# A change to a kernel

A Trainium2 kernel in raw Bass. Each change is traced through the code before it is run; then its result is given, and at the end why.

## The inputs

From the reference program:

~~~python
D_MODEL = 1024
BATCH = 1
SEQ = 1024
DEPTH = 2
DEC_BATCH = 8
DEC_SEQ = 8
PAST_LEN = 4096
PAGE_SIZE = 128
HEAD_DIM = 64
GMLP_HEADS = 8
GMLP_WIDTH = GMLP_HEADS * HEAD_DIM
CHUNK = 128
ATTN_HEADS = 8
KV_HEADS = 2
GQA_GROUP = ATTN_HEADS // KV_HEADS
ATTN_WIDTH = ATTN_HEADS * HEAD_DIM
KV_WIDTH = KV_HEADS * HEAD_DIM
WINDOW = 128
ROPE_THETA = 10000.0
MIX_WIDTH = GMLP_WIDTH + ATTN_WIDTH
IN_WIDTH = 2 * GMLP_WIDTH + ATTN_WIDTH + 2 * KV_WIDTH
D_FF = 2816
CONV_WIDTH = 3
LN_EPS = 1e-5
DEEPNORM_ALPHA = (2.0 * DEPTH) ** 0.25
DEEPNORM_BETA = (8.0 * DEPTH) ** -0.25
NEG_INF = -1e30
kernel_name = "hybrid_gmlp_swa_sink_convffn_deepnorm_step"
_drawn_inputs = setup_inputs
def setup_inputs(seed: int = 0) -> dict:
    key = jax.random.key(seed)
    ks = jax.random.split(key, 24)
    def nrm(k, shape, scale):
        return jax.random.normal(k, shape, jnp.float32) * scale
    return {
        "x_prompt": nrm(ks[0], (BATCH, SEQ, D_MODEL), 1.0),
        "x_sample": nrm(ks[1], (DEC_BATCH, DEC_SEQ, D_MODEL), 1.0),
        "cache_swa_k": nrm(ks[2], (DEPTH, DEC_BATCH, WINDOW, KV_HEADS, HEAD_DIM), 1.0),
        "cache_swa_v": nrm(ks[3], (DEPTH, DEC_BATCH, WINDOW, KV_HEADS, HEAD_DIM), 1.0),
        "cache_conv": nrm(ks[4], (DEPTH, DEC_BATCH, CONV_WIDTH - 1, 2 * D_FF), 1.0),
        "w_in": nrm(ks[5], (DEPTH, D_MODEL, IN_WIDTH), D_MODEL ** -0.5),
        "gmlp_ln_g": 1.0 + nrm(ks[6], (DEPTH, GMLP_HEADS, HEAD_DIM), 0.02),
        "gmlp_ln_b": nrm(ks[7], (DEPTH, GMLP_HEADS, HEAD_DIM), 0.02),
        "w_spatial": nrm(ks[8], (DEPTH, GMLP_HEADS, CHUNK, CHUNK), 0.5 * CHUNK ** -0.5),
        "b_spatial": 1.0 + nrm(ks[9], (DEPTH, GMLP_HEADS, CHUNK), 0.02),
        "attn_sinks": nrm(ks[10], (DEPTH, ATTN_HEADS), 0.5),
        "w_out": nrm(ks[11], (DEPTH, MIX_WIDTH, D_MODEL), MIX_WIDTH ** -0.5 * DEEPNORM_BETA),
        "ln1_g": 1.0 + nrm(ks[12], (DEPTH, D_MODEL), 0.02),
        "ln1_b": nrm(ks[13], (DEPTH, D_MODEL), 0.02),
        "w_up": nrm(ks[14], (DEPTH, D_MODEL, 2 * D_FF), D_MODEL ** -0.5),
        "conv_w": nrm(ks[15], (DEPTH, CONV_WIDTH, 2 * D_FF), CONV_WIDTH ** -0.5),
        "conv_b": nrm(ks[16], (DEPTH, 2 * D_FF), 0.02),
        "w_down": nrm(ks[17], (DEPTH, D_FF, D_MODEL), D_FF ** -0.5 * DEEPNORM_BETA),
        "ln2_g": 1.0 + nrm(ks[18], (DEPTH, D_MODEL), 0.02),
        "ln2_b": nrm(ks[19], (DEPTH, D_MODEL), 0.02),
    }
def setup_inputs(seed=0):
    import zlib
    import numpy as np
    out = dict(_drawn_inputs(seed))
    spreads = {}
    factors = {'gmlp_ln_g': 2.733,
     'gmlp_ln_b': 2.867,
     'b_spatial': 8.0,
     'attn_sinks': 8.0,
     'conv_b': 6.132}
    for name, (base, spread) in spreads.items():
        noise = np.random.default_rng([zlib.crc32(name.encode()), seed]).standard_normal(out[name].shape)
        drawn = base * np.exp(spread * noise) if base else spread * noise
        out[name] = __import__('jax').numpy.asarray(drawn.astype(out[name].dtype))
    for name, factor in factors.items():
        out[name] = (out[name] * factor).astype(out[name].dtype)
    return out
~~~

## The kernel

This version passes the check below. Parts that the changes do not touch are left out, as marked.

~~~python
from contextlib import ExitStack
import numpy as np
import concourse.bass as bass
from concourse import mybir
F32 = mybir.dt.float32
F32R = mybir.dt.float32r
ACT = mybir.ActivationFunctionType
ALU = mybir.AluOpType
AX = mybir.AxisListType
P = 128
D, SEQ, DEPTH, DB, DS = 1024, 1024, 2, 8, 8
HD, HEADS, KV, WINDOW, PAST = 64, 8, 2, 128, 4096
DFF = 2816
NS = DB * DS
T = SEQ + NS
KD = D // P
HK = KD // 2
NB = SEQ // P
HT = SEQ // 2
HS = NS // 2
HW_ = HT + HS
CH = [(0, 384), (384, 768), (768, T)]
INT = 14
NZ = 10
FT = DFF // P
UPT = 2 * FT
ORDER = [0, 1, 2, 3, 4, 5, 10, 11, 12, 13, 6, 7, 8, 9]
T_ZV, T_K, T_V, T_ZU, T_Q = 0, 4, 5, 6, 10
MIX = 6
EPS = 1e-5
ALPHA = (2.0 * DEPTH) ** 0.25
SCALE = HD ** -0.5
NEG = -1e30
# ... lines 34 to 40 stand in the diff
G3 = [(0, 1, 2), (3, 4, 5), (6, 7, 8)]
KORD = [4, 5, 6, 7, 0, 1, 2, 3]
OUTU = len(G3) * KD
WIO = INT + OUTU
DNU = len(G3) * FT
C0 = HS - 2
SA = HS + SEQ
UW = SA + DB * (2 + DS)
CV = UW - 2 - C0
UWX = UW + 8
B_11, B_12, B_S2, B_S1, B_S3, B_22, B_S4 = range(7)
SPLIT = [B_11, B_12, B_S2, B_S1, B_22, B_S3, B_S4]
SUMS = [B_S1, B_S2, B_S4, B_S3]
def tokens(t):
    return P if t < NB else NS
def gm_at(n0, b, step):
    last = b == NB
    if step == 1:
        at = 1 if b == 0 else GM_V * (b - 1) + 5
    elif step == GM_V:
        at = GM_V * (b + 1) + (0 if last else 1)
    elif step <= 4 or last:
        at = GM_V * b + step
    else:
        at = GM_V * b + step + 1
    return n0 * GM_V + at
def slot_of(which, t):
    return t % 3 if which else CORD.index(t) % 3
def ln_n(l, which, t):
    return (2 * l + which) * NTOK + (t if which else CORD.index(t))
def c_n(l, t):
    return l * NTOK + CORD.index(t)
def on_pool(f, b):
    return f == 0 or b < 2
def lo_n(l, f, b):
    if f == 0:
        return l * (7 + 2 * (FT - 1)) + SPLIT.index(b) + 1
    if b < 2:
        return l * (7 + 2 * (FT - 1)) + 7 + 2 * (f - 1) + b + 1
    return l * 5 * (FT - 1) + 5 * (f - 1) + SPLIT.index(b) - 1
def parts(t):
    return 1 if t < HK else 3
def xo_n(l, t, part):
    last = C3[2]
    n = sum(parts(u) for u in CORD[:6])
    if t in last:
# ... lines 87 to 103 left out
def trunk(nc, x_prompt, x_sample, cache_k, cache_v, cache_conv, w_in, gmlp_g, gmlp_b, w_spatial,
# ... lines 105 to 108 left out
    with ctx:
# ... lines 110 to 153 left out
        assert h_off + INT * T * 4 <= end, (h_off + INT * T * 4, end)
# ... lines 155 to 169 left out
        hT = at("hT", [P, INT, T], h_off)
# ... lines 171 to 179 left out
        cosT = at("cosT", [P, T], a_off)
        sinT = at("sinT", [P, T], a_off + 4352)
# ... lines 182 to 184 left out
        swk = at("swk", [P, T], a_off + 8704)
# ... lines 186 to 199 left out
        mix = hT[:, MIX:MIX + KD, :]
# ... lines 201 to 221 left out
        ps = ctx.enter_context(nc.psum_tensor("ps", [P, 8, 512], F32))
        S = {}
        for n in ("id_landed const_landed x_landed0 x_landed1 x_landed2 x_landed3 x_tr x_hi x_lo par_landed cs_landed bd_landed bd_zero par_tr "
                  "par_ev wt_tr wt_ev wt_ok wa_landed0 wa_landed1 w_hi w_lo in_done in_ev zu_ev zu_gelu gated "
                  "g_dve g_pe g_act gv_out k_sw k_rot q_sw0 q_sw1 q_rot a_sm a_max a_m a_neg a_vr a_exp a_den a_rd a_nrm "
# ... lines 227 to 296 left out
        def _(sp):
# ... lines 298 to 324 left out
            def up_cols(l, f):
                s0 = (2 + 2 * f) % 4
                if f == 0:
                    sp.wait_ge(S["w_lo"], l * WIO + INT + OUTU - 2)
                elif f == 1:
                    sp.wait_ge(S["w_lo"], l * WIO + INT + OUTU)
# ... lines 331 to 409 left out
            def body(l):
# ... lines 411 to 439 left out
                sp.dma_start(cosT[:], c_cos).then_inc(S["cs_landed"], 16)
                sp.dma_start(sinT[:], c_sin).then_inc(S["cs_landed"], 16)
# ... lines 442 to 446 left out
                for qd in range(4):
                    o = 32 * (qd ^ 1)
                    sp.dma_start(swk[32 * qd:32 * qd + 32, :], hT[o:o + 32, T_K, :]).then_inc(S["k_sw"], 16)
                pair_in(l, 5)
                sp.wait_ge(S["g_dve"], gm_at(l * (NB + 1), NB, 9))
                sp.dma_start(o_gv[l].rearrange("b t h d -> (b t) (h d)"), cb[0:NS, :]).then_inc(S["gv_out"], 16)
                pair_in(l, 6)
                def swap_q(b):
                    if b >= 2:
                        sp.wait_ge(S["q_rot"], 3 * (l * NB + b - 2) + 3)
                    for qd in range(4):
                        o = 32 * (qd ^ 1)
                        sp.dma_start(swq[b % 2][32 * qd:32 * qd + 32, :, 0:tokens(b)],
                                     hT[o:o + 32, T_Q:T_Q + 4, rows_of(b)]).then_inc(S[f"q_sw{b % 2}"], 16)
# ... lines 461 to 550 left out
        def _(pool):
            pool.memset(zero2[:], 0.0)
            pool.memset(epsT[:], EPS).then_inc(S["pad_ok"], 1)
            def lo_in(l, j):
                slot = j % 4
                pool.wait_ge(S["w_hi"], l * WIO + j + 1)
                pool.tensor_tensor(wl[j % 2][:], wraw[slot // 2][:, :, 128 * (slot % 2):128 * (slot % 2) + 128],
                                   wh[j % 2][:].bitcast(F32), ALU.subtract).then_inc(S["w_lo"], 1)
            def lo_out(l, c):
                pool.wait_ge(S["w_hi"], l * WIO + INT + c + 1)
# ... lines 561 to 564 left out
            def rotate(l, b):
                n, p = l * NB + b, b % 2
                cols = slice(b * P, b * P + P)
                if b == 0:
                    pool.wait_ge(S["in_ev"], l * NZ + 10)
                    pool.wait_ge(S["cs_landed"], 32 * (l + 1))
                    pool.wait_ge(S["k_rot"], 3 * (l + 1))
                if b >= 2:
                    pool.wait_ge(S["pe_s"], 2 * (n - 2) + 2)
                pool.tensor_tensor(qr[p][:], hT[:, T_Q:T_Q + 4, cols], cosT[:, cols].unsqueeze(1).to_broadcast([P, 4, P]), ALU.mult)\
                    .then_inc(S["q_rot"], 1)
                pool.wait_ge(S[f"q_sw{p}"], (l * (5 - p) + b // 2 + 1) * 64)
                pool.tensor_tensor(swq[p][:], swq[p][:], sinT[:, cols].unsqueeze(1).to_broadcast([P, 4, P]), ALU.mult).then_inc(S["q_rot"], 1)
                pool.wait_ge(S["q_rot"], 3 * n + 2)
                pool.tensor_tensor(qr[p][:], qr[p][:], swq[p][:], ALU.add).then_inc(S["q_rot"], 1)
            def lo_up(l, f, b):
                pool.wait_ge(S["u_hi"], 7 * (l * FT + f) + SPLIT.index(b) + 1)
                pool.tensor_tensor(bl[b][:], block_of(f, b), bh[b][:].bitcast(F32), ALU.subtract).then_inc(S["u_lop"], 1)
            def sum_up(l, f, b):
                n = 4 * (l * FT + f)
                a11, a12, a21, a22 = (block_of(f, q) for q in (B_11, B_12, B_S1, B_22))
                if b == B_S1:
                    pool.wait_ge(S[f"wu_landed{f % 2}"], 32 * (l * (FT // 2) + f // 2 + 1))
                    pool.tensor_tensor(a21, a21, a22, ALU.add).then_inc(S["u_sum"], 1)
                elif b == B_S2:
                    pool.wait_ge(S["u_lop"], lo_n(l, f, B_11))
                    pool.wait_ge(S["u_sum"], n + 1)
                    pool.tensor_tensor(a11, a21, a11, ALU.subtract).then_inc(S["u_sum"], 1)
                elif b == B_S4:
                    pool.wait_ge(S["u_lop"], lo_n(l, f, B_12))
                    pool.wait_ge(S["u_sum"], n + 2)
                    pool.tensor_tensor(a12, a12, a11, ALU.subtract).then_inc(S["u_sum"], 1)
                else:
                    pool.wait_ge(S["u_lov" if f else "u_lop"], lo_n(l, f, B_22))
                    pool.tensor_tensor(a22, a22, a11, ALU.subtract).then_inc(S["u_sum"], 1)
            def residual(l, t):
                n = ln_n(l, 1, t)
                rz = rzd[t % 3][0:tokens(t), :]
                pool.wait_ge(S[f"rz_landed{t % 3}"], 16 * (6 * l + 3 + t // 3 + 1))
                pool.tensor_tensor(rz, rz, gain[0][0:tokens(t), :], ALU.mult).then_inc(S["xp1"], 1)
                pool.wait_ge(S["xp1"], l * NTOK + t + 1)
                pool.tensor_tensor(rz, rz, gain[1][0:tokens(t), :], ALU.add).then_inc(S["xp"], 1)
            def body(l):
                for j in range(2, 4):
                    lo_in(l, j)
                if l:
                    pool.wait_ge(S["d_done"], l * NTOK)
                pool.wait_ge(S["par_tr"], l + 1)
                pool.memset(BD[:], 0.0).then_inc(S["bd_zero"], 1)
                lo_in(l, 4)
                pool.wait_ge(S["wt_ev"], l + 1)
# ... lines 616 to 624 stand in the diff
                    rotate(l, b)
                lo_in(l, INT - 1)
                for b in range(5, 7):
                    rotate(l, b)
                lo_out(l, 0)
                rotate(l, NB - 1)
                for c in range(1, OUTU):
                    lo_out(l, c)
                lo_up(l, 0, B_11)
                lo_up(l, 0, B_12)
                for b in (B_S1, B_S2, B_S4):
                    sum_up(l, 0, b)
                for b in (B_S2, B_S1, B_22):
                    lo_up(l, 0, b)
                sum_up(l, 0, B_S3)
                lo_up(l, 0, B_S3)
                lo_up(l, 0, B_S4)
                for f in range(1, FT):
                    lo_up(l, f, B_11)
                    lo_up(l, f, B_12)
                    for b in SUMS:
                        sum_up(l, f, b)
                pool.wait_ge(S["gain_landed"], 64 * (l + 1))
                for t in range(NTOK):
                    residual(l, t)
                if l < DEPTH - 1:
                    lo_in(l + 1, 0)
                    lo_in(l + 1, 1)
            lo_in(0, 0)
            lo_in(0, 1)
            for l in range(DEPTH):
                body(l)
        @block.scalar
        def _(act):
            def hi_in(l, j):
                slot, n = j % 4, j // 2
                q = n % 2
                tot = [7, 6][q]
                mine = sum(4 if m in (3, 4) else 1 for m in range(q, n + 1, 2))
                act.wait_ge(S[f"wa_landed{q}"], 16 * (l * tot + mine))
                if j >= 2:
                    act.wait_ge(S["in_done"], l * 3 * INT + (5 if j == 2 else 3 * (j - 1)))
                elif l:
                    act.wait_ge(S["d_used"], used_d(l - 1, DNU - 4 + j)[1])
                act.activation(wh[j % 2][:], wraw[slot // 2][:, :, 128 * (slot % 2):128 * (slot % 2) + 128],
                               ACT.Copy).then_inc(S["w_hi"], 1)
            def hi_out(l, c):
                act.wait_ge(S[f"wc_landed{(c + 2) % 4}"], wc_count(l, c))
                if c < 2:
                    act.wait_ge(S["in_done"], l * 3 * INT + 39 + 3 * c)
                else:
                    act.wait_ge(S["w_lo"], l * WIO + INT + c - 1)
# ... lines 677 to 683 left out
            def m_hi(l, op):
                k0, k1, t0, t1 = M_OPS[op]
                if op == 0:
                    act.wait_ge(S["in_done"], (l + 1) * 3 * INT)
# ... lines 688 to 820 left out
            def body(l):
                def evac_in(p, c):
# ... lines 823 to 828 left out
                    act.wait_ge(S["in_done"], l * 3 * INT + (2 * c + p + 1 if p < 2 else 3 * p + c + 1))
                    e = act.activation(hT[:, t, a:b], ps[:, 3 * (p % 2) + c, 0:b - a], ACT.Gelu if t < 4 else ACT.Copy)
# ... lines 831 to 847 left out
                for b in range(NB + 1):
                    q = tokens(b)
                    n = l * (NB + 1) + b
                    act.wait_ge(S["g_dve"], gm_at(l * (NB + 1), b, 4))
                    act.activation(sq[0:q, :], cb[0:q, :], ACT.Square).then_inc(S["g_act"], 1)
                    act.wait_ge(S["g_dve"], gm_at(l * (NB + 1), b, 5))
                    act.activation(gst[0:q, 2, :], gst[0:q, 1, :], ACT.Sqrt, bias=epsT[0:q, 0:1], scale=1.0 / HD)\
                        .then_inc(S["g_act"], 1)
                    for u in (2 * b, 2 * b + 1):
                        evac_in(4 + u // 3, u % 3)
                def zu_evac(u):
                    z, (a, b) = u // 3, CH[u % 3]
                    act.wait_ge(S["in_done"], l * 3 * INT + 30 + u + 1)
                    act.activation(hT[:, T_ZU + z, a:b], ps[:, u % 2, 0:b - a], ACT.Copy).then_inc(S["zu_ev"], 1)
                    if u % 3 == 2:
                        if z < 2:
                            hi_in(l, 12 + z)
                        else:
                            hi_out(l, z - 2)
                def zu_gelu(pair):
                    act.wait_ge(S["zu_ev"], l * 12 + 6 * pair + 6)
                    zu = hT[:, T_ZU + 2 * pair:T_ZU + 2 * pair + 2, :]
                    act.activation(zu, zu, ACT.Gelu).then_inc(S["zu_gelu"], 1)
                zu_evac(0)
                zu_evac(1)
                act.wait_ge(S["gv_out"], 16 * (l + 1))
                def o_evac(b):
                    act.wait_ge(S["pe_pv"], l * NB + b + 1)
                    act.activation(hT[:, T_Q:T_Q + 4, b * P:b * P + P], ps[:, 6, :].rearrange("p (j q) -> p j q", q=P), ACT.Copy)\
                        .then_inc(S["a_oev"], 1)
                for b in range(NB):
                    n = l * NB + b
                    for hf in range(2):
                        if hf and b:
                            o_evac(b - 1)
                        act.wait_ge(S["a_neg"], 2 * n + hf + 1)
                        for h in range(4 * hf, 4 * hf + 4):
                            act.activation(Sb[:, h, :], Sb[:, h, :], ACT.Exp, bias=ast[:, 1, h:h + 1],
                                           accum_out=ast[:, 3, h:h + 1])
                        act.activation(ast[:, 4, 4 * hf:4 * hf + 4], ast[:, 2, 4 * hf:4 * hf + 4], ACT.Exp).then_inc(S["a_exp"], 1)
                    for u in range(ZAT[b], ZAT[b + 1]):
                        zu_evac(u)
                    after(act, "pe_pv", n)
                    for hf in range(2):
                        for sl in range(2):
                            k = 4 * n + 2 * hf + sl
                            act.wait_ge(S["pe_tr"], k + 1)
# ... lines 895 to 904 stand in the diff
                        if g == 0:
                            if kk < 3:
                                m_hi(l, 2 + kk)
                            elif kk == 5:
                                act.wait_ge(S["s_dve"], l * 18 + 13)
                                for u in range(4):
                                    act.activation(Ss[:, u, :], Ss[:, u, :], ACT.Exp, bias=sst[:, 1, u:u + 1], accum_out=sst[:, 3, u:u + 1])
                                act.activation(sst[:, 4, :], sst[:, 2, :], ACT.Exp).then_inc(S["s_act"], 1)
                        else:
                            t0, t1, t2 = C3[g - 1]
                            if kk == 0:
                                deviation(l, 0, t0)
                                normal(l, t0)
                            elif kk == 1:
                                deviation(l, 0, t1)
                                normal(l, t1)
                                turned(l, t0)
                            elif kk == 2:
                                deviation(l, 0, t2)
                                normal(l, t2)
                                operands_hi(l, t0)
                            elif kk == 3:
                                turned(l, t1)
                            elif kk == 4:
                                operands_hi(l, t1)
                            elif kk == 5:
                                turned(l, t2)
                            elif kk == 6:
                                operands_hi(l, t2)
                        c = KD * g + kk
                        if c + 2 < OUTU:
                            hi_out(l, c + 2)
                        if g == 0 and kk == 7:
                            act.wait_ge(S["s_pe"], 6 * l + 6)
                            act.activation(hT[:, T_Q:T_Q + 4, SEQ:T], ps[:, 6, 0:4 * NS].rearrange("p (j q) -> p j q", q=NS), ACT.Copy)\
                                .then_inc(S["s_act"], 1)
                            m_hi(l, 5)
                t0, t1, t2 = C3[2]
                deviation(l, 0, t0)
                block_hi(l, 0, B_11)
                normal(l, t0)
                block_hi(l, 0, B_12)
                deviation(l, 0, t1)
                normal(l, t1)
                deviation(l, 0, t2)
                normal(l, t2)
# ... lines 951 to 1006 left out
        def _(dve):
# ... lines 1008 to 1017 left out
            def joined_rz(l, which, t):
# ... lines 1019 to 1027 left out
                e = dve.scalar_tensor_tensor(out=r, in0=r, scalar=ALPHA, in1=ps[0:q, 2 * i:2 * i + 2, :], op0=ALU.mult, op1=ALU.add)
                if t == NB:
                    e.then_inc(S["ln_s"], 1)
                    dve.wait_ge(S["ln_s"], 2 * l + which + 1)
                    e = dve.scalar_tensor_tensor(out=r, in0=r, scalar=1.0, in1=ps[q:2 * q, 2 * i:2 * i + 2, :], op0=ALU.mult, op1=ALU.add)
# ... lines 1033 to 1045 left out
            def scaled(l, which, t):
# ... lines 1047 to 1049 left out
                if which == 0:
                    dve.wait_ge(S["ln_rs"], n + 1)
                    dve.scalar_tensor_tensor(out=nmr[0:q, i, :], in0=mv[0:q, i, 0:1], scalar=-1.0, in1=rst[0:q, i, :],
                                             op0=ALU.mult, op1=ALU.mult).then_inc(S["ln_nm"], 1)
            def gained(l, t):
                n, i, q = ln_n(l, 1, t), t % 3, tokens(t)
                rz = rzd[i][0:q, :]
                dve.scalar_tensor_tensor(out=rz, in0=rz, scalar=mv[0:q, i, 0:1], in1=gain[2][0:q, :], op0=ALU.subtract, op1=ALU.mult)\
# ... lines 1058 to 1060 left out
                dve.scalar_tensor_tensor(out=rz, in0=rz, scalar=rst[0:q, i, :], in1=gain[3][0:q, :], op0=ALU.mult, op1=ALU.add)\
                    .then_inc(S["ln_y"], 1)
            def turned(l, t):
                dve.wait_ge(S["z_tr"], c_n(l, t) + 1)
                for k in range(HK, KD):
                    e = dve.tensor_scalar(mix[:, k, rows_of(t)], ps[:, 7, P * (k - HK):P * (k - HK) + tokens(t)],
                                          lnp[:, k:k + 1], lnp[:, 8 + k:9 + k], ALU.mult, ALU.add)
# ... lines 1068 to 1132 left out
            def joined(l, f, out):
# ... lines 1134 to 1138 left out
                if out == "c11":
                    dve.wait_ge(S["snap_g"], n + 1)
                    dve.tensor_tensor(g1, first(f), done(B_12), ALU.add).then_inc(S["u_c11"], 1)
                elif out == "u2":
                    dve.tensor_tensor(u1, first(f), done(B_S2), ALU.add).then_inc(S["u_u2"], 1)
                elif out == "v":
                    dve.wait_ge(S["u_u2"], n + 1)
                    dve.tensor_tensor(g2, u1, done(B_S1), ALU.add).then_inc(S["u_v"], 1)
                elif out == "u3":
                    dve.wait_ge(S["u_v"], n + 1)
                    dve.tensor_tensor(u1, u1, done(B_S3), ALU.add).then_inc(S["u_u3"], 1)
                elif out == "c22":
                    dve.wait_ge(S["u_v"], n + 1)
                    dve.tensor_tensor(u2, g2, done(B_S3), ALU.add).then_inc(S["u_c22"], 1)
                elif out == "c21":
                    dve.wait_ge(S["u_u3"], n + 1)
                    dve.tensor_tensor(u1, u1, done(B_22), ALU.add).then_inc(S["u_c21"], 1)
                else:
                    dve.wait_ge(S["u_c22"], n + 1)
                    dve.tensor_tensor(g2, g2, done(B_S4), ALU.add).then_inc(S["u_c12"], 1)
            def conv_gate(l, f):
                n, x, y = l * FT + f, gu[f % 2][:, 0, :], hg[f % 2]
                dve.wait_ge(S["tap_g"], n + 1)
                dve.scalar_tensor_tensor(out=y[:], in0=x[:, C0 + 1:C0 + 1 + CV], scalar=par[:, f, 17:18], in1=y[:], op0=ALU.mult, op1=ALU.add)\
                    .then_inc(S["cv_g1"], 1)
                dve.wait_ge(S["cv_g1"], n + 1)
                dve.scalar_tensor_tensor(out=y[:], in0=x[:, C0 + 2:C0 + 2 + CV], scalar=par[:, f, 18:19], in1=y[:], op0=ALU.mult, op1=ALU.add)\
                    .then_inc(S["cv_g"], 1)
            def conv_up(l, f):
                n, x = l * FT + f, gu[f % 2][:, 1, :]
                dve.wait_ge(S["tap_u"], n + 1)
                dve.scalar_tensor_tensor(out=hu[:], in0=x[:, C0 + 1:C0 + 1 + CV], scalar=par[:, FT + f, 17:18], in1=hu[:], op0=ALU.mult, op1=ALU.add)\
                    .then_inc(S["cv_u1"], 1)
                dve.wait_ge(S["cv_u1"], n + 1)
                dve.scalar_tensor_tensor(out=hu[:], in0=x[:, C0 + 2:C0 + 2 + CV], scalar=par[:, FT + f, 18:19], in1=hu[:], op0=ALU.mult, op1=ALU.add)\
                    .then_inc(S["cv_u"], 1)
            def product(l, f):
# ... lines 1176 to 1178 left out
                dve.tensor_tensor(hg[f % 2][:], hg[f % 2][:], hu[:], ALU.mult).then_inc(S["prod"], 1)
# ... lines 1180 to 1202 left out
            def body(l):
# ... lines 1204 to 1212 left out
                dve.tensor_scalar(nsinkp[:], ps[:, 6, 480:481], -1.0, None, ALU.mult)
                dve.tensor_scalar(nsink[:], sinkb[:], -1.0, None, ALU.mult).then_inc(S["par_ev"], 1)
# ... lines 1215 to 1217 left out
                gd = S["g_dve"]
                def heads(x):
                    return x.rearrange("p (h d) -> p h d", d=HD)
                def gm(b, step):
                    q = tokens(b)
                    n = l * (NB + 1) + b
                    blk = hT[:, T_ZV:T_ZV + 4, b * P:b * P + q]
                    tok = cb[0:q, :]
                    pz = heads(ps[0:q, 6, :])
                    def behind(st):
                        dve.wait_ge(S["g_dve"], gm_at(l * (NB + 1), b, st))
                    def bc(x):
                        return x.unsqueeze(2).to_broadcast([q, HEADS, HD])
                    if step == 1:
                        e = dve.tensor_copy(zst[:, :, 0:q], blk)
                    elif step == 2:
                        dve.wait_ge(S["g_pe"], 2 * n + 1)
                        e = dve.tensor_reduce(out=gst[0:q, 0, :], in_=pz, op=ALU.add, axis=AX.X)
                    elif step == 3:
                        behind(2)
                        e = dve.tensor_scalar(gst[0:q, 0, :], gst[0:q, 0, :], -1.0 / HD, None, ALU.mult)
                    elif step == 4:
                        behind(3)
                        e = dve.tensor_tensor(heads(tok), pz, bc(gst[0:q, 0, :]), ALU.add)
                    elif step == 5:
                        dve.wait_ge(S["g_act"], 2 * n + 1)
                        e = dve.tensor_reduce(out=gst[0:q, 1, :], in_=heads(sq[0:q, :]), op=ALU.add, axis=AX.X)
                    elif step == 6:
                        dve.wait_ge(S["g_act"], 2 * n + 2)
                        e = dve.reciprocal(gst[0:q, 2, :], gst[0:q, 2, :])
                    elif step == 7:
                        behind(6)
                        e = dve.tensor_tensor(heads(tok), heads(tok), bc(gst[0:q, 2, :]), ALU.mult)
                    elif step == 8:
                        behind(7)
                        e = dve.tensor_tensor(tok, tok, gB[0:q, :], ALU.mult)
                    elif step == 9:
                        behind(8)
                        e = dve.tensor_tensor(tok, tok, bB[0:q, :], ALU.add)
                    else:
                        dve.wait_ge(S["g_pe"], 2 * n + 2)
                        if b < NB:
                            e = dve.tensor_tensor(blk, ps[:, 7, :].rearrange("p (j t) -> p j t", t=P), bT[:], ALU.add)
                        else:
                            for j in range(4):
                                f_ = ps[:, 7, 0:4 * NS].rearrange("p (j b t) -> p j b t", b=DB, t=DS)[:, j]
# ... lines 1264 to 1273 stand in the diff
                        gm(b + 1, 1)
# ... lines 1275 to 1287 stand in the diff
                    n, hs = l * NB + b, slice(4 * hf, 4 * hf + 4)
                    k = 2 * n + hf
                    dve.wait_ge(S["pe_s"], k + 1)
                    after(dve, "pe_tr", 2 * k - 2 if b else 4 * n)
                    dve.scalar_tensor_tensor(out=Sb[:, hs, :], in0=ps[:, 2:4, :].rearrange("p b (h k) -> p (b h) k", k=2 * P),
                                             scalar=SCALE, in1=mask[:, 1 if b else 2, :].unsqueeze(1).to_broadcast([P, 4, 2 * P]),
                                             op0=ALU.mult, op1=ALU.add).then_inc(S["a_sm"], 1)
                    dve.wait_ge(S["a_sm"], k + 1)
                    dve.tensor_reduce(out=ast[:, 0, hs], in_=Sb[:, hs, :], op=ALU.max, axis=AX.X).then_inc(S["a_max"], 1)
                    dve.wait_ge(S["a_max"], k + 1)
                    dve.scalar_tensor_tensor(out=ast[:, 1, hs], in0=ast[:, 0, hs], scalar=-1.0, in1=nsink[:, hs],
                                             op0=ALU.mult, op1=ALU.min).then_inc(S["a_m"], 1)
                    dve.wait_ge(S["a_m"], k + 1)
                    dve.tensor_tensor(ast[:, 2, hs], ast[:, 1, hs], sinkb[:, hs], ALU.add).then_inc(S["a_neg"], 1)
                def softmax_out(b, hf):
                    k, hs = 2 * (l * NB + b) + hf, slice(4 * hf, 4 * hf + 4)
                    dve.wait_ge(S["a_exp"], k + 1)
                    dve.tensor_tensor(ast[:, 5, hs], ast[:, 3, hs], ast[:, 4, hs], ALU.add).then_inc(S["a_den"], 1)
                    dve.wait_ge(S["a_den"], k + 1)
                    dve.reciprocal(ast[:, 5, hs], ast[:, 5, hs]).then_inc(S["a_rd"], 1)
                    dve.wait_ge(S["a_rd"], k + 1)
                    dve.tensor_tensor(Sb[:, hs, :], Sb[:, hs, :], ast[:, 5, hs].unsqueeze(2).to_broadcast([P, 4, 2 * P]), ALU.mult)\
                        .then_inc(S["a_nrm"], 1)
                def gate(pair):
                    dve.wait_ge(S["zu_gelu"], 2 * l + pair + 1)
                    dve.wait_ge(S["g_dve"], (l + 1) * (NB + 1) * GM_V)
                    zu = hT[:, T_ZU + 2 * pair:T_ZU + 2 * pair + 2, :]
                    dve.tensor_tensor(zu, zu, hT[:, T_ZV + 2 * pair:T_ZV + 2 * pair + 2, :], ALU.mult).then_inc(S["gated"], 1)
                for b in range(NB):
                    n = l * NB + b
                    softmax_in(b, 0)
                    softmax_in(b, 1)
# ... lines 1320 to 1332 stand in the diff
                def seqs(x):
                    return x.rearrange("p j (b t) -> p j b t", t=DS)
                def s_after(k):
                    dve.wait_ge(S["s_dve"], 18 * l + k)
                dve.wait_ge(S["pe_pv"], (l + 1) * NB)
                dve.tensor_copy(kcT[:, :, P:P + DS], hT[:, T_K, SEQ:T].rearrange("p (b t) -> p b t", t=DS)).then_inc(sd, 1)
                dve.wait_ge(S["q_sw0"], (l * 5 + 5) * 64)
                for j in range(4):
                    q_in = hT[:, T_Q + j, SEQ:T].rearrange("p (b t) -> p b t", t=DS)
                    e = dve.tensor_tensor(qs[:, j], q_in, cosT[:, SEQ:T].rearrange("p (b t) -> p b t", t=DS), ALU.mult)
                e.then_inc(sd, 1)
                dve.tensor_tensor(swq[0][:, :, 0:NS], swq[0][:, :, 0:NS], sinT[:, SEQ:T].unsqueeze(1).to_broadcast([P, 4, NS]), ALU.mult)\
                    .then_inc(sd, 1)
                s_after(3)
                dve.tensor_tensor(qs, qs, seqs(swq[0][:, :, 0:NS]), ALU.add).then_inc(sd, 1)
                dve.wait_ge(S["s_pe"], 6 * l + 1)
                s_after(4)
                dve.tensor_copy(kvs[:], ps[0:NS, 6, 0:2 * P]).then_inc(sd, 1)
                dve.tensor_copy(vnew[:, 0:4, :], ps[0:DS, 7, :].rearrange("p (j d) -> p j d", d=P)).then_inc(sd, 1)
                dve.wait_ge(S["s_pe"], 6 * l + 2)
                dve.tensor_copy(vnew[:, 4:8, :], ps[0:DS, 6, :].rearrange("p (j d) -> p j d", d=P)).then_inc(sd, 1)
                dve.tensor_copy(kcT[:, 0:4, 0:P], ps[:, 7, :].rearrange("p (j s) -> p j s", s=P)).then_inc(sd, 1)
                m_lo(l, 2)
                m_lo(l, 3)
                dve.wait_ge(S["s_pe"], 6 * l + 3)
                dve.tensor_copy(kcT[:, 4:8, 0:P], ps[:, 6, :].rearrange("p (j s) -> p j s", s=P)).then_inc(sd, 1)
                m_lo(l, 4)
                dve.wait_ge(S["s_pe"], 6 * l + 4)
                src = ps[:, 6:8, :].rearrange("p b (g k) -> p (b g) k", k=256)[:, :, 0:P + DS]
                dve.scalar_tensor_tensor(out=Ss[:], in0=src, scalar=SCALE, in1=smask[:].unsqueeze(1).to_broadcast([P, 4, P + DS]),
                                         op0=ALU.mult, op1=ALU.add).then_inc(sd, 1)
                s_after(10)
                dve.tensor_reduce(out=sst[:, 0, :], in_=Ss[:], op=ALU.max, axis=AX.X).then_inc(sd, 1)
                s_after(11)
                dve.scalar_tensor_tensor(out=sst[:, 1, :], in0=sst[:, 0, :], scalar=-1.0, in1=nsinkp[:].to_broadcast([P, 4]),
                                         op0=ALU.mult, op1=ALU.min).then_inc(sd, 1)
                s_after(12)
                dve.tensor_tensor(sst[:, 2, :], sst[:, 1, :], sinkp[:].to_broadcast([P, 4]), ALU.add).then_inc(sd, 1)
                dve.wait_ge(S["s_act"], 2 * l + 1)
                dve.tensor_tensor(sst[:, 5, :], sst[:, 3, :], sst[:, 4, :], ALU.add).then_inc(sd, 1)
                s_after(14)
                dve.reciprocal(sst[:, 5, :], sst[:, 5, :]).then_inc(sd, 1)
                s_after(15)
                dve.tensor_tensor(Ss[:], Ss[:], sst[:, 5, :].unsqueeze(2).to_broadcast([P, 4, P + DS]), ALU.mult).then_inc(sd, 1)
                dve.wait_ge(S["s_pe"], 6 * l + 5)
                dve.tensor_copy(pTs[:], ps[:, 6, :].rearrange("p (g q) -> p g q", q=P)).then_inc(sd, 1)
# ... lines 1379 to 1467 left out
        def _(pe):
# ... lines 1469 to 1506 left out
            def body(l):
# ... lines 1508 to 1560 left out
                for b in range(NB + 1):
# ... lines 1562 to 1564 left out
                    pe.wait_ge(S["g_dve"], gm_at(l * (NB + 1), b, 1))
# ... lines 1566 to 1574 left out
                    pe.wait_ge(S["g_dve"], gm_at(l * (NB + 1), b, 9))
                    for h in range(HEADS):
                        o = 64 * (h % 2)
                        rhs = Wt[:, h, :] if q == P else BD[:, h, :]
                        e = nc.tensor.matmul(ps[o:o + 64, 7, q * (h // 2):q * (h // 2) + q], cb[0:q, 64 * h:64 * h + 64], rhs,
                                             start=True, stop=True)
                    e.then_inc(S["g_pe"], 1)
                def zu(u):
                    if u % 3 == 0:
                        pe.wait_ge(S["w_lo"], l * WIO + 10 + u // 3 + 1)
                    if u < 2:
                        pe.wait_ge(S["in_ev"], l * NZ + 9)
                    else:
                        pe.wait_ge(S["zu_ev"], l * 12 + u - 1)
                    chunk(u // 3, u % 3, u % 2)
                def scores(b, hf):
                    n = l * NB + b
                    pe.wait_ge(S["q_rot"], 3 * n + 3)
                    k0 = P * max(b - 1, 0)
                    after(pe, "a_sm", 2 * n + hf)
                    for j in range(2 * hf, 2 * hf + 2):
                        for kv in range(KV):
                            o = 64 * kv
                            e = nc.tensor.matmul(ps[:, 2 + kv, 256 * (j % 2):256 * (j % 2) + 2 * P], qr[b % 2][o:o + 64, j, :],
                                                 hT[o:o + 64, T_K, k0:k0 + 2 * P], start=True, stop=True)
                    e.then_inc(S["pe_s"], 1)
                def values_in(b):
                    n = l * NB + b
                    after(pe, "a_vr", n)
                    pe.transpose(ps[:, 7, 0:P], hT[:, T_V, rows_of(b)], ident[:]).then_inc(S["pe_vtr"], 1)
                def turned(b, hf):
                    pe.wait_ge(S["a_nrm"], 2 * (l * NB + b) + hf + 1)
                    for sl in range(2):
                        k = 4 * (l * NB + b) + 2 * hf + sl
                        after(pe, "a_ptev", k - 1 if b or hf else 4 * l * NB)
                        for i in range(4):
                            e = pe.transpose(ps[:, 4 + sl, P * i:P * i + P], Sb[:, 4 * hf + i, P * sl:P * sl + P], ident[:])
                        e.then_inc(S["pe_tr"], 1)
                def values(b):
                    n = l * NB + b
                    pe.wait_ge(S["a_ptev"], 4 * n + 4)
                    pe.wait_ge(S["a_vr"], n + 1)
                    after(pe, "a_oev", n)
                    for kv in range(KV):
                        o = 64 * kv
                        for sl in range(2):
                            e = nc.tensor.matmul(ps[o:o + 64, 6, :], vring[:, (b - 1 + sl) % 2 if b else sl, o:o + 64],
                                                 pTb[:, sl, 4 * kv:4 * kv + 4, :], start=(sl == 0), stop=(sl == 1))
# ... lines 1623 to 1630 stand in the diff
                    for u in range(ZAT[b], ZAT[b + 1]):
                        zu(u)
                    if b < NB - 1:
                        values_in(b + 1)
                        scores(b + 1, 0)
                    turned(b, 0)
                    turned(b, 1)
                    if b < NB - 1:
                        scores(b + 1, 1)
                    values(b)
                pe.transpose(ps[:, 7, P:2 * P], hT[:, T_K, rows_of(NB - 1)], ident[:]).then_inc(S["kv_tr"], 1)
                sp_ = S["s_pe"]
                def samp_turn():
                    pe.wait_ge(S["kv_ev"], l + 1)
                    pe.wait_ge(S["a_oev"], (l + 1) * NB)
                    pe.transpose(ps[0:NS, 6, 0:P], hT[:, T_K, SEQ:T], ident[:])
                    pe.transpose(ps[0:NS, 6, P:2 * P], hT[:, T_V, SEQ:T], ident[:])
                    for b in range(4):
                        e = pe.transpose(ps[0:DS, 7, P * b:P * b + P], hT[:, T_V, SEQ + DS * b:SEQ + DS * b + DS], ident[:])
                    e.then_inc(sp_, 1)
                def samp_turn2():
                    pe.wait_ge(S["kvc_landed"], 32 * (l + 1))
                    pe.wait_ge(S["s_dve"], 18 * l + 6)
                    for b in range(4, DB):
                        pe.transpose(ps[0:DS, 6, P * (b - 4):P * (b - 4) + P], hT[:, T_V, SEQ + DS * b:SEQ + DS * b + DS], ident[:])
                    for b in range(4):
                        e = pe.transpose(ps[:, 7, P * b:P * b + P], kraw[:, b, :], ident[:])
                    e.then_inc(sp_, 1)
                def samp_keys():
                    pe.wait_ge(S["s_dve"], 18 * l + 7)
                    for b in range(4, DB):
                        e = pe.transpose(ps[:, 6, P * (b - 4):P * (b - 4) + P], kraw[:, b, :], ident[:])
                    e.then_inc(sp_, 1)
                def samp_scores():
                    pe.wait_ge(S["s_dve"], 18 * l + 9)
                    for g in range(4):
                        for u in range(4):
                            b, kv = 2 * g + u // 2, u % 2
                            o = 64 * kv
                            e = nc.tensor.matmul(ps[32 * u:32 * u + 32, 6 + g // 2, 256 * (g % 2):256 * (g % 2) + P + DS],
                                                 qr[0][o:o + 64, b // 4, 32 * (b % 4):32 * (b % 4) + 32], kcT[o:o + 64, b, :], start=True, stop=True)
                    e.then_inc(sp_, 1)
                def samp_turned():
                    pe.wait_ge(S["s_dve"], 18 * l + 16)
                    for g in range(4):
                        pe.transpose(ps[:, 6, P * g:P * g + P], Ss[:, g, 0:P], ident[:])
# ... lines 1677 to 1689 left out
                def out_hi(c):
                    pe.wait_ge(S["w_hi"], l * WIO + INT + c + 1)
                    return rh[c % 2]
                def out_lo(c):
                    pe.wait_ge(S["w_lo"], l * WIO + INT + c + 1)
# ... lines 1695 to 1830 left out
def constants():
# ... lines 1832 to 1836 left out
    cosT = np.concatenate([cos] * 4, axis=0).astype(np.float32)
    sinT = np.concatenate([-sin, sin] * 2, axis=0).astype(np.float32)
# ... lines 1839 to 1850 left out
    return dict(c_cos=cosT, c_sin=sinT, c_mask=mask, c_smask=smask, c_ident=ident, c_sel=sel)
# ... lines 1852 to 1872 left out
~~~

## The check

Each version is built for the chip and then run in the instruction-level simulator with its race detector on. The run must end, and the outputs must be finite and agree with the reference within bounds. A version can fail by a data race, a semaphore race, a deadlock, NaN or inf, wrong values, a read of memory that it has not written, or a refusal by the build. The simulator fills memory that was never written with NaN and refuses most reads of bytes that still belong to an earlier tile.

## Change 1, to the kernel above

~~~diff
--- before.py
+++ after.py
@@ -34,7 +34,7 @@
 XS = 4
 GM_V = 10
 NTOK = NB + 1
-ZC = [2, 1, 2, 1, 2, 1, 1, 0]
+ZC = [2, 1, 1, 2, 1, 1, 1, 1]
 ZAT = [2 + sum(ZC[:b]) for b in range(NB + 1)]
 C3 = [(0, 1, 2), (3, 4, 8), (5, 6, 7)]
 CORD = [t for g in C3 for t in g]
@@ -616,9 +616,11 @@
                 pool.wait_ge(S["bd_zero"], l + 1)
                 pool.affine_select(out=Wt[:], in_=Wt[:], compare_op=ALU.is_ge, fill=0.0, base=0,
                                    pattern=[[0, HEADS], [1, P]], channel_multiplier=-1).then_inc(S["wt_ok"], 1)
-                for j in range(5, INT - 2):
+                for j in range(5, INT - 3):
                     lo_in(l, j)
-                for b in range(3):
+                rotate(l, 0)
+                lo_in(l, INT - 3)
+                for b in range(1, 3):
                     rotate(l, b)
                 lo_in(l, INT - 2)
                 for b in range(3, 5):
@@ -895,10 +897,11 @@
                             src = ps[:, 4 + sl, :].rearrange("p (k c) -> p k c", k=2)
                             dst = pTb[:, sl, :, :].rearrange("p (k f j) q -> p k f (j q)", k=2, f=2)[:, :, hf, :]
                             act.activation(dst, src, ACT.Copy).then_inc(S["a_ptev"], 1)
-                    if b in (2, 6):
-                        zu_gelu(b // 4)
+                    if b == 2:
+                        zu_gelu(0)
                 m_hi(l, 0)
                 o_evac(NB - 1)
+                zu_gelu(1)
                 m_hi(l, 1)
                 for g in range(3):
                     for kk in range(KD):
@@ -1264,10 +1267,20 @@
                                 b_ = bT[:, j, 0:DS].unsqueeze(1).to_broadcast([P, DB, DS])
                                 e = dve.tensor_tensor(blk[:, j, :].rearrange("p (b t) -> p b t", t=DS), f_, b_, ALU.add)
                     e.then_inc(gd, 1)
+                def keys():
+                    dve.wait_ge(S["k_sw"], 64 * (l + 1))
+                    dve.wait_ge(S["cs_landed"], 32 * (l + 1))
+                    kT = hT[:, T_K, :]
+                    dve.tensor_tensor(kT, kT, cosT[:], ALU.mult).then_inc(S["k_rot"], 1)
+                    dve.tensor_tensor(swk[:], swk[:], sinT[:], ALU.mult).then_inc(S["k_rot"], 1)
+                    dve.wait_ge(S["k_rot"], 3 * l + 2)
+                    dve.tensor_tensor(kT, kT, swk[:], ALU.add).then_inc(S["k_rot"], 1)
                 gm(0, 1)
                 for b in range(NB + 1):
                     if b:
                         gm(b - 1, 10)
+                    if b == 5:
+                        keys()
                     for st in (2, 3, 4):
                         gm(b, st)
                     if b < NB:
@@ -1275,13 +1288,6 @@
                     for st in range(5, 10):
                         gm(b, st)
                 gm(NB, 10)
-                dve.wait_ge(S["k_sw"], 64 * (l + 1))
-                dve.wait_ge(S["cs_landed"], 32 * (l + 1))
-                kT = hT[:, T_K, :]
-                dve.tensor_tensor(kT, kT, cosT[:], ALU.mult).then_inc(S["k_rot"], 1)
-                dve.tensor_tensor(swk[:], swk[:], sinT[:], ALU.mult).then_inc(S["k_rot"], 1)
-                dve.wait_ge(S["k_rot"], 3 * l + 2)
-                dve.tensor_tensor(kT, kT, swk[:], ALU.add).then_inc(S["k_rot"], 1)
                 dve.wait_ge(S["k_rot"], 3 * l + 3)
                 dve.memset(vring[:, 1, :], 0.0)
                 def softmax_in(b, hf):
@@ -1320,13 +1326,14 @@
                     dve.wait_ge(S["pe_vtr"], n + 1)
                     after(dve, "pe_pv", n)
                     dve.tensor_copy(vring[:, b % 2, :], ps[:, 7, 0:P]).then_inc(S["a_vr"], 1)
-                    if b in (3, 7):
-                        gate(b // 4)
+                    if b == 3:
+                        gate(0)
                     softmax_out(b, 0)
                     softmax_out(b, 1)
                 m_lo(l, 0)
                 dve.wait_ge(S["kv_tr"], l + 1)
                 dve.tensor_copy(ktok[:], ps[:, 7, P:2 * P]).then_inc(S["kv_ev"], 1)
+                gate(1)
                 m_lo(l, 1)
                 sd = S["s_dve"]
                 qs = qr[0][:, 0:2, :].rearrange("p a c -> p (a c)").rearrange("p (b j t) -> p j b t", j=4, t=DS)
@@ -1623,8 +1630,9 @@
                     e.then_inc(S["pe_pv"], 1)
                 zu(0)
                 zu(1)
+                pe.wait_ge(S["g_dve"], (l + 1) * (NB + 1) * GM_V)
+                values_in(0)
                 pe.wait_ge(S["k_rot"], 3 * (l + 1))
-                values_in(0)
                 scores(0, 0)
                 scores(0, 1)
                 for b in range(NB):
~~~

### Trace

1. The hunks, in order.
- `ZC` becomes `[2,1,1,2,1,1,1,1]`; it sets which zu chunks (banks 0 and 1) PE and ACT handle in each attention block.
- Pool: `rotate(l, 0)` moves ahead of `lo_in(l, 11)`; semaphores q_rot, w_lo; buffers qr, swq, wl.
- ACT: `zu_gelu(1)` moves from b == 6 to after `o_evac(NB - 1)`.
- DVE: the key rotation becomes `keys()`, called at gm block b == 5; buffers hT T_K, swk, cosT, sinT; semaphore k_rot.
- DVE: `gate(1)` moves from b == 7 to after the ktok copy; semaphores zu_gelu, gated.
- PE: a g_dve wait is added, and `values_in(0)` (bank 7) goes before the k_rot wait.

2. Chunk counts. The old ZC sums to 10 with ZAT `[2,4,5,7,8,10,11,12,12]`. The new sum is 10 with ZAT `[2,4,5,6,8,9,10,11,12]`. Chunks 0 and 1 are issued first, so u runs over 0..11 exactly once on both engines. `zu_gelu(0)` at b == 2 waits zu_ev >= 12l+6. ACT has then evacuated u = 0..5, exactly six, so the wait is met. `zu_gelu(1)` waits 12l+12 after b = 7, which handles u = 11. The counts hold.

3. Banks 0 and 1. PE `zu(u)` waits `l * 12 + u - 1`, which means chunk u-2 has left bank u%2. For u = 5 the value is 4 and for u = 11 it is 10. ACT waits in_done 30+u+1. The waits depend on u, not b, so regrouping leaves them exact. PE runs its b group before ACT needs it. No bank fault follows.

4. Does the new Pool order close a cycle through the weights? Pool now runs lo_in 5..10, rotate 0, lo_in 11, rotate 1 and 2, lo_in 12, rotate 3 and 4, lo_in 13, rotate 5 and 6, lo_out 0, rotate 7. `zu(0)` and `zu(1)` need w_lo 11 from lo_in(10), still ahead of rotate 0. `zu(3)` in b = 0 needs w_lo 12 from lo_in(11). PE reaches it after scores(0,*), which need q_rot 3 from rotate 0. Rotate 0 waits on in_ev 10, cs_landed, k_rot and q_sw0, and none of the printed suppliers needs chunk 3. The sp lines that call `swap_q(0)` are left out.

5. Middle and last weight tiles. hi_in(12) follows zu_evac(2), ACT b = 0, with in_done 33. hi_in(13) follows zu_evac(5), b = 2, with in_done 36. PE takes `zu(6)` in b = 3; w_lo 13 comes before rotate 3, already awaited by scores(3,0) in b = 2. `zu(9)` falls in b = 5 and needs w_lo 14, which precedes rotate 5. rotate(3) waits pe_s 4, scores(1,1), issued in PE b = 0. rotate(5) waits pe_s 8, issued in b = 2. Both are earlier than their consumers.

6. Could lo_out(0), ahead of rotate 7, now need u = 11? PE issues u = 11 only in b = 7, while scores(7,0) in b = 6 needs rotate 7. The printed wait of lo_out(0) is w_hi INT+1, from hi_out(0) after zu_evac(8) in ACT b = 4. Its in_done bound is 39 = 30+9, chunk 8. hi_out(1) needs 42 and comes in b = 7, while lo_out(1) is after rotate 7. The rest of lo_out is left out; printed values show no cycle.

7. Can `keys()` block at gm b = 5? ACT in block b evacuates u = 2b and 2b+1, starting at tile position 4. K is position 4, complete at u = 2 in b = 1. By the end of b = 4, u = 9 is done. The four swk DMAs give 64 per layer and are issued before `pair_in(l, 5)` and before sp's wait for gm step 9 of the last block. So sp need not pass a wait on later gm work in the printed lines. The wait before those DMAs is left out.

8. Are the key bytes ordered? The DMAs read all of T_K, so k_sw 64(l+1) follows the partition-swapped copy, and the evacuation too if the left-out wait before those DMAs is for it. cs_landed 32(l+1) covers cosT and sinT. The final add waits k_rot 3l+2, both multiplies. Scores read T_K behind k_rot 3(l+1). V is untouched. The retained 3l+3 wait precedes the vring memset. The operands are the same SBUF tensors on VectorE as before. `keys()` does not increment g_dve, so gm_at stays right.

9. Old k_rot also implied that gm was finished. PE's `values_in(0)` overwrites bank 7, which gm(8, 10) reads. The new wait is `(l + 1) * (NB + 1) * GM_V`: 90, then 180, precisely the increments through gm(8, 10). Scores write banks 2 and 3. Position 9 occupied banks 3, 4, 5, and q_rot carries in_ev 10, so ACT has left them. The PSUM skill page's warning about two engines in one bank and quadrant is met.

10. Pool also lost that implied order. `rotate(l, 0)` now may write qr[0] after in_ev 10 and k_rot while DVE runs gm(8, 6..10). Its first multiply reads T_Q and cosT; gm(8, 6..10) uses T_ZV, cb, gst, gB, bB, bT in SBUF. Different names throughout. If qr shared bytes with one of these that gm(8, 6..10) uses, the first multiply would race. The qr allocation is left out. The swq DMAs are issued after sp's wait on gm step 9. No printed line shows an overlap.

11. Late gate. ACT: m_hi(0), o_evac(7), zu_gelu(1), m_hi(1). DVE: m_lo(0), kv_ev, gate(1), m_lo(1). gate(1) waits zu_gelu 2l+2, whose ACT instruction needs zu_ev and pe_pv only, provided m_hi(0) does not need the second gate. `KORD` starts with 4..7, the attention tiles, which fits op 0 not reading gated tiles; M_OPS is left out. kv_ev precedes gate(1), so PE's samp_turn is not held. The gate touches tiles 8, 9 and 2, 3; o_evac writes 10..13.

12. Weighing. The riskiest visible access is PE's bank 7 transpose under gm(8, 10), closed by `pe.wait_ge(S["g_dve"], (l + 1) * (NB + 1) * GM_V)`. Residual risk is a hidden alias of qr with gm scratch (a race), then a hidden wait in m_hi(0) or in sp before swap_q(0) (a deadlock). The printed lines support neither, so the forecast is a pass.

Verdict before the run: it passes the check (chance of passing: 70 in 100).

### Result

The version passed the check. It also gave the right result on a Trainium2 chip.

## Why change 1 passed

A near version failed with a data race:

~~~text
PsumBankConflict: PSUM bank conflict (core 0): PE WRITE(ps) and the earlier DVE READ(ps) both use PSUM bank 7, partitions 0-31, and nothing orders them: the earlier instruction is DVE instruction #112 and engine PE is only synchronized with DVE instructions through #108.
Prior Instruction I-6822 : DVE TensorTensor out=[dt.float32@hT_108_set+4288:[[15232, 128], [1, 64]]] in=[dt.float32@ps_set+3776:[[4096, 128], [1, 64]], dt.float32@bT_110_set+384:[[512, 128], [0, 8], [1, 8]]] op=AluOpType.add  update:S[g_dve]++1
[cut]
~~~

From that version to this one:

~~~diff
--- before.py
+++ after.py
@@ -1631,6 +1631,7 @@
                 zu(0)
                 zu(1)
+                pe.wait_ge(S["g_dve"], (l + 1) * (NB + 1) * GM_V)
+                values_in(0)
                 pe.wait_ge(S["k_rot"], 3 * (l + 1))
-                values_in(0)
                 scores(0, 0)
                 scores(0, 1)
~~~

The easiest break is bank 7. `gm(NB, 10)` reads `ps[:, 7, 0:4 * NS]` on VectorE in four `tensor_tensor` instructions, and `values_in(0)` then writes `ps[:, 7, 0:P]` from TensorE.

In the earlier kernel the key rotation followed `gm(NB, 10)` on VectorE, so `k_rot` at `3 * (l + 1)` also said that those reads were over. With `keys()` called at `b == 5`, it no longer says so.

The near version kept only the `k_rot` wait before `values_in(0)`. Its message names DVE #112, the read at `ps_set+3776`. Since 3776 = 7 * 512 + 192, that is bank 7, `j` = 3. It also says PE was synchronized only through #108, likely `gm(NB, 9)`, for whose value PE waits before the second group of gm matmuls. The PE write is likely `values_in(0)`; its instruction is cut.

The passing version waits for `(l + 1) * (NB + 1) * GM_V`, which is 90 and then 180. #112 itself carries the `g_dve` increment that completes the count, and the three reads before it precede it in VectorE's in-order queue.

The deciding rule is in the PSUM skill page and the message: two engines on one bank and quadrant must be ordered. The page adds that the chip raises an error instead of arbitrating. The near version on a chip: not run.

The trace in hindsight. Step 9 decided it: it named the order that `k_rot` used to imply, the bank 7 write of `values_in(0)` against `gm(8, 10)`, and the 90 and 180 that close it. The near run confirms that pair. Steps 4, 6, 7, 10 and 11 rested in part on left-out lines: the `swap_q` calls, the rest of `lo_out`, the wait before the swk DMAs, the qr allocation and `M_OPS`. Step 11's reading of `KORD` was a guess. The pass settles for the checker that no race from a qr alias and no deadlock through `m_hi(l, 0)` or sp occurs. The chip run adds a right result there.

To carry over. When a block moves earlier on its engine, list every wait on its semaphore elsewhere and check which later accesses that wait had also covered, PSUM bank reuse first.
